# A change to a kernel

A Trainium2 kernel in raw Bass. Each change is traced through the code before it is run; then its result is given, and at the end why.

## The inputs

From the reference program:

~~~python
D_MODEL = 1024
BATCH = 1
SEQ = 512
DEPTH = 2
CHUNK = 64
RMS_EPS = 1e-6
DN_WIDTH = D_MODEL // 2
DN_DHEAD = 128
DN_HEADS = DN_WIDTH // DN_DHEAD
DN_CONV = 4
SA_WIDTH = D_MODEL // 4
SA_DHEAD = 64
SA_HEADS = SA_WIDTH // SA_DHEAD
SA_DKV = SA_DHEAD
IDX_HEADS = 4
IDX_DHEAD = 64
IDX_TOPK_MAX = 256
Q_BLOCK = 128
HG_WIDTH = D_MODEL // 4
HG_DHEAD = 64
HG_HEADS = HG_WIDTH // HG_DHEAD
D_MIX = DN_WIDTH + SA_WIDTH + HG_WIDTH
D_FF = 2816
FFN_CONV = 3
SPLIT_SIZES = (DN_WIDTH, DN_WIDTH, DN_WIDTH, DN_WIDTH, DN_HEADS, DN_HEADS,
               SA_WIDTH, SA_DKV, SA_DKV, IDX_HEADS * IDX_DHEAD, IDX_DHEAD, IDX_HEADS,
               HG_WIDTH, HG_WIDTH, HG_WIDTH, HG_WIDTH)
D_IN = sum(SPLIT_SIZES)
SPLIT_POINTS = tuple(int(p) for p in np.cumsum(SPLIT_SIZES)[:-1])
HEAD_DIM = 64
LRU_WIDTH = D_MODEL // 2
LRU_BLOCKS = LRU_WIDTH // HEAD_DIM
SB_HEADS = D_MODEL // 256
FOX_HEADS = D_MODEL // 256
SB_WIDTH = SB_HEADS * HEAD_DIM
CONV_WIDTH = 4
LRU_C = 8.0
def setup_inputs(seed=0):
    out = dict(first_inputs(seed))
    for name, value in second_inputs(seed + 1).items():
        if name != "x":
            out[name + "_2"] = value
    return out
def setup_inputs(seed=0):
    import zlib
    import numpy as np
    out = dict(_drawn_inputs(seed))
    spreads = {}
    factors = {'hg_lb': 7.337,
     'hg_norm': 2.996,
     'b_fgate_2': 34.216,
     'conv_b_2': 2.889,
     'b_rgate_2': 57.214,
     'b_igate_2': 32.888,
     'g_qk_2': 3.513}
    for name, (base, spread) in spreads.items():
        noise = np.random.default_rng([zlib.crc32(name.encode()), seed]).standard_normal(out[name].shape)
        drawn = base * np.exp(spread * noise) if base else spread * noise
        out[name] = __import__('jax').numpy.asarray(drawn.astype(out[name].dtype))
    for name, factor in factors.items():
        out[name] = (out[name] * factor).astype(out[name].dtype)
    return out
~~~

## The kernel

This version passes the check below. Parts that the changes do not touch are left out, as marked.

~~~python
from contextlib import ExitStack
import math
import numpy as np
import concourse.bass as bass
from concourse import mybir
ALU = mybir.AluOpType
ACT = mybir.ActivationFunctionType
F32 = mybir.dt.float32
FR = mybir.dt.float32r
U32 = mybir.dt.uint32
AX = mybir.AxisListType.X
ENGINES = ("pe", "act", "dve", "pool", "sp")
LOG_EXP, TANH = "natural_log_exp_and_others", ("sigmoid_and_others", "exp_and_others", "silu_and_others")
TABLES = {ACT.Exp: (LOG_EXP,), ACT.Ln: (LOG_EXP,), ACT.Tanh: TANH, ACT.Sigmoid: TANH[:1],
# ... lines 15 to 87 left out
class Step:
    def __init__(self, queue, issue, waits, cost, tables=None):
        self.queue, self.eng, self.issue, self.waits, self.cost, self.tables = queue, queue.eng, issue, waits, cost, tables
        self.sem, self.by, self.load, self.rests, self.n = None, 0, None, False, None
    def then_inc(self, sem, n):
        if n:
            value = self.queue.program.value
            value[sem] = value.get(sem, 0) + n
            self.sem, self.by = sem, n
            return sem, value[sem]
class Queue:
    def __init__(self, program, lane, eng):
        self.program, self.eng, self.sem, self.waits = program, eng, f"{lane}_{eng}", []
    def wait_ge(self, *pairs):
        self.waits += flat(list(pairs))
    def put(self, issue, cost, tables=None):
        s = Step(self, issue, self.waits, cost, tables)
        s.section = self.program.section
        self.waits = []
        self.program.steps.append(s)
# ... lines 108 to 123 left out
    def activation(self, out, x, func, **kw):
        tables = (kw.pop("table"),) if "table" in kw else TABLES.get(func)
        kw = {k: v for k, v in kw.items() if v is not None}
        cost = 60 + 0.88 * width(out) + 90 * ("scale" in kw and not isinstance(kw["scale"], float))
        return self.put(lambda e: e.activation(out, x, func, **kw), cost, tables)
# ... lines 129 to 156 left out
class Lane:
    def __init__(self, program, name):
        self.pe, self.act, self.dve, self.pool, self.sp = (Queue(program, name, e) for e in ENGINES)
def wide_zeros(program):
    return program.zeros[:, 0:1].to_broadcast([128, 128])
class Program:
    def __init__(self):
        self.lanes, self.steps, self.value = {}, [], {}
        self.zeros = self.spinner = self.section = None
# ... lines 166 to 175 left out
def graph(steps):
# ... lines 177 to 190 left out
    for s in steps:
        leads = LEADS.get(s.section, {})
        s.rank += leads.get(s.queue.sem.rsplit("_", 1)[0], 0.0) + leads.get(s.queue.sem, 0.0)
def schedule(steps, switch=1300.0, dma=2000.0, pace=0.9, floor=3300):
# ... lines 195 to 203 left out
    while left:
        t, e = min((clock[e] if ready[e] else max(clock[e], min(later[e])[0]), e)
                   for e in engines if ready[e] or later[e])
        if e == "pe":
            array.pass_to(t)
            if (alone or unfinished is not None) and not ready[e]:
                while array.behind(t, goal, 0.0):
                    out = min(alone.items())[1] if alone else unfinished
                    f = steps[0].queue.program.nothing(out, bool(alone), 512)
# ... lines 213 to 217 left out
                    f = steps[0].queue.program.nothing(out, bool(alone), n)
# ... lines 219 to 228 left out
        way = {**DEFAULT, **WAYS.get(steps[pick[1]].section, {})}
# ... lines 230 to 284 left out
        for sem, value in s.waits:
# ... lines 286 to 289 left out
        for sem, value in need.items():
# ... lines 291 to 297 left out
        self.ap, self.sem, self.free, self.full = ap, sem, [], None
# ... lines 299 to 610 left out
S = 512
# ... lines 612 to 673 left out
class Memory:
    def __init__(self, nc, ctx, A):
        self.nc, self.A, self.program = nc, A, Program()
# ... lines 677 to 687 left out
        self.eps = self.place("eps", [P, 4])
        self.spinner = self.program.spinner = self.ones = self.place("spinner", [P, P], FR)
        self.program.zeros = self.place("zeros", [P, 32], FR)
        self.acc = Slot(self.place("acc", [P, S]))
        self.stat = [Slot(self.place(f"stat{i}", [P, 12])) for i in range(2)]
# ... lines 693 to 719 left out
        self.ffn, self.modulate, self.output = self.lane("ffn"), self.lane("modulate"), self.lane("output")
# ... lines 721 to 726 left out
    def lane(self, name):
        return self.program.lane(name)
# ... lines 729 to 747 left out
def chunk(mem, src, cols, parts=None):
# ... lines 749 to 752 left out
    q.act.wait_ge(landed, w.free)
    w.hi_ready = q.act.activation(w.hi[:, 0:n], r.ap[:, 0:n], ACT.Copy).then_inc(q.act.sem, 1)
    q.dve.wait_ge(w.hi_ready)
    w.lo_ready = q.dve.tensor_tensor(w.lo[:, 0:n], r.ap[:, 0:n], w.hi[:, 0:n].bitcast(F32), ALU.subtract).then_inc(q.dve.sem, 1)
    r.free = [w.lo_ready]
    w.h = w.hi[:, 0:n].rearrange("p (k m) -> p k m", m=cols)
    w.l = w.lo[:, 0:n].rearrange("p (k m) -> p k m", m=cols)
    return w
def loads(mem, dram, cols, chunks, modulate):
    k = 0
    for n in chunks:
        w = chunk(mem, dram[:, k:k + n, :], cols)
        mem.due += 36 if modulate else 0
        if mem.due >= 65:
            mem.due -= 65
            next(mem.modulation, None)
        yield w, k, n
        k += n
def multiply(mem, w, j, out, xh, xl, x_ready, k, nk, free, inc):
    q = mem.dense
    q.pe.wait_ge(w.hi_ready, x_ready, free)
    q.pe.matmul(out, w.h[:, j, :], xh, start=k == 0, stop=False)
    q.pe.matmul(out, w.h[:, j, :], xl, start=False, stop=False)
    q.pe.wait_ge(w.lo_ready)
    return q.pe.matmul(out, w.l[:, j, :], xh, start=False, stop=k == nk - 1).then_inc(q.pe.sem, inc)
def product(mem, dram, cols, xh, xl, x_ready, bank, chunks=(8,), modulate=False):
    out, nk = bank.ap[0:cols, :], sum(chunks)
    for w, k0, n in loads(mem, dram, cols, chunks, modulate):
        for j in range(n):
            k = k0 + j
            done = multiply(mem, w, j, out, xh[:, k, :], xl[:, k, :], x_ready[k], k, nk, bank.free, 1 if j == n - 1 else 0)
        w.free = [done]
    return done
def together(mem, tiles, banks):
    ws = [chunk(mem, dram, P) for dram in tiles]
    for h, c in enumerate(HALVES):
        for k in range(NT):
            for w, b in zip(ws, banks):
                w.done = multiply(mem, w, k, b.ap[:, c], mem.hh[:, k, c], mem.hl[:, k, c], mem.h_ready[k][h], k, NT, b.free, int(h == 1 and k == NT - 1))
    for w in ws:
        w.free = [w.done]
    return [w.done for w in ws]
def mixed(mem, dram, spare):
    n = 3 + len(spare)
    ws = [chunk(mem, dram[i], P, spare[i - 3] if i > 2 else None) for i in range(n)]
    for k in range(NT):
        for w, b in zip(ws, mem.banks):
            w.done = multiply(mem, w, k, b.ap[:, :], mem.hh[:, k, :], mem.hl[:, k, :], mem.mix_ready[k], k, NT, b.free, int(k == NT - 1))
    for w in ws:
        w.free = [w.done]
    return [w.done for w in ws]
def split(mem):
    for t in mem.tmps + [mem.acc]:
        for half in t.half:
            half.free, half.full = list(t.free), t.full
def join(mem):
    for t in mem.tmps + [mem.acc]:
        t.free = [half.free for half in t.half]
def collect(q, acc, i, src, src_ready, tmp):
    t = tmp.next() if i else acc
    q.act.wait_ge(src_ready, t.free)
    squared = q.act.activation(t.ap[:, :], src, ACT.Square).then_inc(q.act.sem, 1)
    if i:
        q.dve.wait_ge(squared, acc.full)
        squared = q.dve.tensor_tensor(acc.ap[:, :], acc.ap[:, :], t.ap[:, :], ALU.add).then_inc(q.dve.sem, 1)
        t.free = [squared]
    acc.full = squared
def preload_ln(mem):
    q = mem.norm
    q.act.wait_ge(mem.eps_set)
    q.act.activation(mem.eps[:, 3:4], mem.eps[:, 2:3], ACT.Ln).then_inc(q.act.sem, 1)
def add_up(mem, q, t, ready, b, blocks, start, stop):
    for n, j in enumerate(blocks):
        q.pe.wait_ge(ready, mem.con_in, b.free)
        b.done = q.pe.matmul(b.ap[:, j:j + 1], t.ap[:, P * n:P * n + P], mem.k("ones", 1), start=start and n == 0, stop=stop and j == blocks[-1]).then_inc(q.pe.sem, 1)
    t.free = [b.done]
def square(mem, q, t, src, src_ready, b, blocks, start, stop):
    q.act.wait_ge(src_ready, t.free)
    squared = q.act.activation(t.ap[:, 0:P * len(blocks)], src, ACT.Square).then_inc(q.act.sem, 1)
    add_up(mem, q, t, squared, b, blocks, start, stop)
def rstd(mem, q, n, b, blocks, to, stat):
    a, z = blocks[0], blocks[-1] + 1
# ... lines 835 to 848 stand in the diff
    for j in blocks:
        q.pe.wait_ge(s, to.free)
        laid = q.pe.matmul(to.ap[:, P * j:P * j + P], r[:, j - a:j - a + 1].to_broadcast([P, P]), mem.k("ident"), start=True, stop=True).then_inc(q.pe.sem, 1)
    stat.free, to.free, to.laid = [laid], [], laid
    return to
def half_rstd(mem, h, b):
    return rstd(mem, mem.halves[h], D, b, (2 * h, 2 * h + 1), mem.banks[3 + h], mem.stat[h])
def rest(mem, b):
    q = mem.idle
    q.pe.wait_ge(b.free, mem.spinner_set)
    s = q.pe.matmul(b.ap[:, 0:32], wide_zeros(mem.program), mem.spinner[:, 0:32], start=True, stop=True)
    s.rests, s.bank = True, b.ap
    b.free = [s.then_inc(q.pe.sem, 1)]
def ahead(do, rest):
    do(0)
    for i in range(NT):
        if i < NT - 1:
            do(i + 1)
        rest(i)
def normed(mem, gain, shift=None, mod_ready=None):
    used = []
    for i in range(NT):
        mem.h_ready[i] = [None, None]
    for h, c in enumerate(HALVES):
        q, tmp, r, ts = mem.halves[h], Turn([t.half[h] for t in mem.tmps]), mem.r[h], {}
        def scale(i):
            t = ts[i] = tmp.next()
            q.dve.wait_ge(mem.x_ready[i][h], r.laid, t.free, mod_ready, mem.small_in)
            t.full = q.dve.scalar_tensor_tensor(t.ap[:, :], mem.x[:, i, c], gain(i), r.ap[:, c], ALU.mult, ALU.mult).then_inc(q.dve.sem, 1)
            r.free.append(t.full)
            used.append(t.full)
        def parts(i):
            t = ts[i]
            q.act.wait_ge(t.full)
            if shift is None:
                hi = q.act.activation(mem.hh[:, i, c], t.ap[:, :], ACT.Copy).then_inc(q.act.sem, 1)
                q.dve.wait_ge(hi)
                lo = q.dve.tensor_tensor(mem.hl[:, i, c], t.ap[:, :], mem.hh[:, i, c].bitcast(F32), ALU.subtract).then_inc(q.dve.sem, 1)
            else:
                hi = q.act.activation(mem.hh[:, i, c], t.ap[:, :], ACT.Identity, bias=shift(i)).then_inc(q.act.sem, 1)
                q.dve.wait_ge(hi)
                lo = q.dve.scalar_tensor_tensor(mem.hl[:, i, c], t.ap[:, :], shift(i), mem.hh[:, i, c].bitcast(F32), ALU.add, ALU.subtract).then_inc(q.dve.sem, 1)
            t.free = [lo]
            mem.h_ready[i][h] = [hi, lo]
        ahead(scale, parts)
    join(mem)
    return used
def post_norm(mem, m, m_ready):
    old = [list(r) for r in mem.x_ready]
    for h, c in enumerate(HALVES):
        q, tmp, r, scaled = mem.halves[h], Turn([t.half[h] for t in mem.tmps + [mem.acc]]), mem.r[h], {}
        def scale(i):
            two = m[:, i:i + 2, c]
            q.dve.wait_ge(m_ready[i][h], m_ready[i + 1][h], r.laid)
            scaled[i] = q.dve.tensor_tensor(two, two, r.ap[:, c].unsqueeze(1).to_broadcast([P, 2, 256]), ALU.mult).then_inc(q.dve.sem, 1)
            r.free.append(scaled[i])
        scale(0)
        for i in range(0, NT, 2):
            if i + 2 < NT:
                scale(i + 2)
            x = mem.x[:, i:i + 2, c]
            q.dve.wait_ge(scaled[i], old[i][h], old[i + 1][h])
            s = q.dve.tensor_tensor(x, x, m[:, i:i + 2, c], ALU.add).then_inc(q.dve.sem, 1)
            for k in (i, i + 1):
                mem.x_ready[k][h] = s
                square(mem, q, tmp.next(), mem.x[:, k, c], s, mem.banks[5], (2 * h, 2 * h + 1), k == 0, k == NT - 1)
        mem.r[h] = half_rstd(mem, h, mem.banks[5])
def start(mem):
    q, A, eps = mem.norm, mem.A, mem.eps
    mem.eps_set = []
    for n, v in enumerate((EPS, math.log(128.0 ** -0.5), 1.0)):
        mem.eps_set.append(q.pool.memset(eps[:, n:n + 1], v).then_inc(q.pool.sem, 1))
    one = q.pool.memset(mem.acc.ap[:, 0:P], 1.0).then_inc(q.pool.sem, 1)
    q.act.wait_ge(one)
    mem.spinner_set = q.act.activation(mem.spinner[:, :], mem.acc.ap[:, 0:P], ACT.Copy).then_inc(q.act.sem, 1)
    mem.acc.free = [mem.spinner_set]
    mem.spinner_set = [mem.spinner_set, q.pool.memset(mem.program.zeros[:, :].bitcast(F32), 0.0).then_inc(q.pool.sem, 1)]
    preload_ln(mem)
    w = mem.weights
    mem.x_ready = [[None, None] for _ in range(NT)]
# ... lines 929 to 934 left out
    mem.small_in = w.sp.dma_start(mem.small[:, :], A["small"]).then_inc("small_in", 16)
# ... lines 936 to 942 left out
        mem.r[h] = half_rstd(mem, h, b)
# ... lines 944 to 946 left out
    mem.con1_in = mem.weights.sp.dma_start(mem.con[:, 384:], mem.A["con"][:, 384:]).then_inc("con1_in", 16)
    q.act.wait_ge(mem.small_in, mem.h_ready[NT - 1])
    mem.c_ready = q.act.activation(mem.cact[:, :], mem.small[:, 2 * (W1 + W2):2 * (W1 + W2) + 8], ACT.Silu).then_inc(q.act.sem, 1)
# ... lines 950 to 973 left out
    mem.bounds = [[t[:, 16:18], t[:, 18:20], t[:, 20:22]], [t[:, 2:4], t[:, 4:6], t[:, 6:8]]]
    mem.bounds_ready = [rest, minus, least, first]
def up_geglu(mem, l):
    q, bank = mem.ffn, Turn(mem.banks[:5])
    first = together(mem, [mem.A["up1"][l, n] for n in range(3)], mem.banks[0:3])
    for f in range(NF):
        sides = []
        for side in range(2):
# ... lines 982 to 988 left out
            s = q.act.activation(t.ap[:, :], b.ap[:, :], ACT.Copy, scale=w(2)).then_inc(q.act.sem, 1)
# ... lines 990 to 1004 left out
        g.free, v.free = [lo], [s]
        mem.a_ready[f] = [hi, lo]
def up_swiglu(mem, l, j):
    q, bank = mem.ffn, Turn(mem.banks[:5])
# ... lines 1009 to 1011 left out
        done = [first.pop(0) if first else product(mem, mem.A["up2"][l, j, f * 2 + n], P, mem.hh, mem.hl, mem.h_ready, b, modulate=True)
                for n, b in enumerate((g, u))]
        q.act.wait_ge(done[0], t.free)
        s = q.act.activation(t.ap[:, :], g.ap[:, :], ACT.Silu).then_inc(q.act.sem, 1)
        g.free = [s]
        q.dve.wait_ge(s, done[1])
        s = q.dve.tensor_tensor(t.ap[:, :], u.ap[:, :], t.ap[:, :], ALU.mult).then_inc(q.dve.sem, 1)
        u.free = [s]
# ... lines 1020 to 1023 left out
        t.free = [lo]
        mem.a_ready[f] = [hi, lo]
def down(mem, dram, xh, xl, x_ready, chunks, take, halved=1, spare=None, norm=True):
    bank, modulate, whole = Turn(mem.banks[:5]), len(chunks) > 1, NT - halved
# ... lines 1028 to 1050 left out
def keep_m(mem, m, m_ready, gain):
    tmp = Turn(mem.tmps[:3])
    def take(i, b, done, h=None):
# ... lines 1054 to 1059 left out
        s = q.act.activation(m[:, i, c], b.ap[:, c], ACT.Copy, scale=gain(i)).then_inc(q.act.sem, 1)
        b.free = [s]
        m_ready[i] = [s, s] if h is None else [s, None] if h == 0 else [m_ready[i][0], s]
    return take
def add_x(mem, gain, mod_ready, last=False):
    tmp = Turn(mem.tmps[:3])
    def take(i, b, done, h=None):
# ... lines 1067 to 1069 left out
        b.free = [s]
# ... lines 1071 to 1084 left out
    q, done = mem.modulate, []
# ... lines 1086 to 1091 left out
        b.free = [done[-1]]
    mem.crow_ready, mem.crow_used = done, []
def modulation_steps(mem):
    q = mem.modulate
    for l in range(DEPTH):
# ... lines 1097 to 1107 left out
        q.dve.wait_ge(s)
        columns.append(q.dve.tensor_tensor(mem.mod[:, l, :], mem.mod[:, l, :], mem.p2(l, "b_ada", 0, 72), ALU.add).then_inc(q.dve.sem, 1))
        for j in range(3):
            gain, sc, gt = (mem.dmod[:, l, 2 * j, :], mem.mod[:, l, 24 * j + 8:24 * j + 16],
                            mem.mod[:, l, 24 * j + 16:24 * j + 24])
            q.dve.wait_ge(columns, mem.eps_set)
            s = q.dve.scalar_tensor_tensor(gain, sc, mem.eps[:, 2:3], mem.p2(l, "g_norm", 8 * j, 8), ALU.add, ALU.mult).then_inc(q.dve.sem, 1)
            half = (1.0, 1.0) if j == 1 else (0.5, 0.5)
            q.dve.wait_ge(columns)
            e = q.dve.tensor_scalar(mem.dmod[:, l, 2 * j + 1, :], gt, half[0], half[1], ALU.mult, ALU.add).then_inc(q.dve.sem, 1)
            mem.mod_ready[l][j] = [columns[-1], s, e]
        yield
def log1p(mem, q, out, e, w, z, wait):
    q.dve.wait_ge(wait)
    s = q.dve.tensor_scalar(w, e, 2.0, None, ALU.add).then_inc(q.dve.sem, 1)
    q.dve.wait_ge(s)
    s = q.dve.reciprocal(w, w).then_inc(q.dve.sem, 1)
    q.dve.wait_ge(s)
    s = q.dve.tensor_tensor(w, w, e, ALU.mult).then_inc(q.dve.sem, 1)
    q.dve.wait_ge(s)
    s = q.dve.tensor_tensor(z, w, w, ALU.mult).then_inc(q.dve.sem, 1)
    q.dve.wait_ge(s)
    s = q.dve.tensor_scalar(out, z, 1.0 / 17.0, None, ALU.mult).then_inc(q.dve.sem, 1)
    for k in range(7, 0, -1):
        q.dve.wait_ge(s)
        s = q.dve.scalar_tensor_tensor(out, out, 1.0 / (2 * k + 1), z, ALU.add, ALU.mult).then_inc(q.dve.sem, 1)
    q.dve.wait_ge(s)
    s = q.dve.scalar_tensor_tensor(out, out, 1.0, w, ALU.add, ALU.mult).then_inc(q.dve.sem, 1)
    q.dve.wait_ge(s)
    return q.dve.tensor_scalar(out, out, 2.0, None, ALU.mult).then_inc(q.dve.sem, 1)
def product_tok(mem, dram, bank):
    q = mem.dense
    ws = [chunk(mem, dram[:, 4 * k:4 * k + 4, :], 256) for k in range(2)]
    for half in range(2):
        b = bank.next()
        for u in range(2):
            t = 2 * half + u
            out = b.ap[:, 256 * u:256 * u + 256]
            for k in range(8):
                w, j = ws[k // 4], k % 4
                th, tl = mem.hh[:, k, P * t:P * t + P], mem.hl[:, k, P * t:P * t + P]
                q.pe.wait_ge(w.hi_ready, mem.h_ready[k], b.free)
                q.pe.matmul(out, th, w.h[:, j, :], start=k == 0, stop=False)
                q.pe.matmul(out, tl, w.h[:, j, :], start=False, stop=False)
                q.pe.wait_ge(w.lo_ready)
                done = q.pe.matmul(out, th, w.l[:, j, :], start=False, stop=k == 7).then_inc(q.pe.sem, 1 if k == 7 else 0)
        yield 2 * half, b, done
    for w in ws:
        w.free = [done]
def transposes(mem, q, b, blocks, wait):
    for n, x in enumerate(blocks):
        q.pe.wait_ge(wait, b.free)
        s = q.pe.transpose(b.ap[0:width(x), P * n:P * n + x.shape[0]], x, mem.k("ident")).then_inc(q.pe.sem, 1 if n == len(blocks) - 1 else 0)
    return s
def sum_squares(mem, q, y, y_ready, ones, b, t):
    q.act.wait_ge(y_ready, t.free)
    squared = q.act.activation(t.ap[:, :], y, ACT.Square).then_inc(q.act.sem, 1)
    q.pe.wait_ge(squared, b.free, mem.con_in)
    return q.pe.matmul(b.ap[:, :], ones, t.ap[:, :], start=True, stop=True).then_inc(q.pe.sem, 1)
def head_rstd(mem, q, y, y_ready, ones, n, b, t):
    summed = sum_squares(mem, q, y, y_ready, ones, b, t)
    q.act.wait_ge(summed)
    log = q.act.activation(t.ap[:, :], b.ap[:, :], ACT.Ln, bias=mem.eps[:, 0:1], scale=1.0 / n).then_inc(q.act.sem, 1)
    b.free, t.free = [log], []
    q.act.wait_ge(log)
    return q.act.activation(t.ap[:, :], t.ap[:, :], ACT.Exp, scale=-0.5).then_inc(q.act.sem, 1)
def to_mix(mem, q, i, y, y_ready, gain, r, r_ready, t, times=None, times_ready=None):
    q.dve.wait_ge(y_ready, r_ready, t.free)
    s = q.dve.scalar_tensor_tensor(t.ap[:, :], y, gain, r.ap[:, :], ALU.mult, ALU.mult).then_inc(q.dve.sem, 1)
    r.free.append(s)
    if times is not None:
        q.dve.wait_ge(s, times_ready)
        s = q.dve.tensor_tensor(t.ap[:, :], t.ap[:, :], times, ALU.mult).then_inc(q.dve.sem, 1)
    q.act.wait_ge(s, mem.projected)
    hi = q.act.activation(mem.hh[:, i, :], t.ap[:, :], ACT.Copy).then_inc(q.act.sem, 1)
    q.dve.wait_ge(hi)
    lo = q.dve.tensor_tensor(mem.hl[:, i, :], t.ap[:, :], mem.hh[:, i, :].bitcast(F32), ALU.subtract).then_inc(q.dve.sem, 1)
    t.free = [lo]
    mem.mix_ready[i] = [hi, lo]
def run(mem):
# ... lines 1188 to 1198 stand in the diff
        up_geglu(mem, l)
        down(mem, A["down1"][l], mem.ah, mem.al, mem.a_ready, (8, 7, 7), keep_m(mem, mem.m_ffn, m_ready, lambda i: mem.p1(l, "ffn_post", i)))
        post_norm(mem, mem.m_ffn, m_ready)
    for l in range(DEPTH):
        while mem.mod_ready[l][2] is None:
# ... lines 1204 to 1216 stand in the diff
                up_swiglu(mem, l, j // 2)
                down(mem, A["down2"][l, j // 2], mem.ah, mem.al, mem.a_ready, (8, 7, 7),
                          add_x(mem, gate, ready, l == 1 and j == 2), norm=l == 0 or j < 2)
    finish(mem)
def finish(mem):
    q = mem.output
    q.sp.wait_ge(mem.out_done)
    q.sp.end()
def layout1(mem, at):
    def put(name, shape, dtype=F32):
        nonlocal at
        t = mem.place(name, shape, dtype, at)
        at += (4 * int(np.prod(shape[1:])) + 31) // 32 * 32
        return t
    first = at
    mem.pairs = []
    for p in range(2):
        v = Slot()
        v.q = put(f"dq{p}", [P, 2, S])
        k_at = at
        v.k = put(f"dk{p}", [P, 2, S])
        v_at = at
        v.v = put(f"dv{p}", [P, 2, S])
        v.wk = mem.place(f"dwk{p}", [P, 2, S], F32, k_at)
        v.u0 = mem.place(f"du0{p}", [P, 2, 4, P], F32, v_at)
        v.kdec = put(f"dkd{p}", [P, 2, 4, P])
        v.qk = put(f"dqk{p}", [P, 8, 64])
        v.s = Turn([Slot(put(f"ds{p}{i}", [P, 2, P])) for i in range(2)])
        v.u = Turn([Slot(put(f"du{p}{i}", [P, 2, P])) for i in range(2)])
        if p == 0:
            mem.sz = mem.place("sz", [P, 4, S], F32, k_at)
        mem.pairs.append(v)
    b_at = at
    mem.bA, mem.bB, mem.bC, mem.bM, mem.bMT = (Slot(put(n, [P, 8, 64])) for n in ("bA", "bB", "bC", "bM", "bMT"))
    mem.bZ = mem.place("bZ", [P, 8, P], F32, b_at + 2048 * 3)
    mem.bV, mem.bK = Slot(put("bV", [P, 2, 4, P])), Slot(put("bK", [P, 2, 4, P]))
    mem.spare1 = [Slot(), Slot()]
    for i, w in enumerate(mem.spare1):
        w.hi, w.lo = (mem.place(f"w{n}1{i}", [P, 1024], FR, b_at + 8192 * i + 4096 * (n == "l")) for n in "hl")
    mem.av = mem.place("av", [P, 5, 64], F32, at)
    at += 1024
    mem.gs = put("gs", [P, 308])
    mem.qi, mem.ki = put("qi", [P, 4, S]), put("ki", [P, S])
    mem.ysa = mem.qi.rearrange("p (t x) s -> p t x s", x=2)[:, :, 0, :]
    mem.score = [put("b0", [P, P])] + [put(f"score{i}", [P, P * (i + 1)]) for i in range(1, 4)]
    mem.logit = [Slot(put(f"logit{i}", [P, S])) for i in range(2)]
    mem.apt = Slot(put("apt", [P, S]))
    mem.ast = [Slot(put(f"ast{i}", [P, 8])) for i in range(6)]
    mem.hq, mem.hk, mem.hb, mem.hg = (mem.place(n, [P, 2, S], F32, 16512 + 4096 * i) for i, n in enumerate(("hq", "hk", "hb", "hg")))
    mem.hi, mem.hw = put("hi", [P, 4, 256]), mem.place("hw", [P, 4, 2, 64], F32, 229344 - 4096)
    mem.he, mem.ht = mem.acc, Turn([mem.mod_sum, Slot(put("ht", [P, S]))])
    mem.ha, mem.hkd = Slot(put("ha", [P, 8, 64])), Slot(put("hkd", [P, 4, P]))
    mem.hs = Slot(put("hs", [P, 64, 7]))
    mem.hgl = put("hgl", [P, 2, 8])
    assert at <= 229344 - 4096, at
    mem.m_mix = mem.place("m_mix", [P, NT, S], F32, first)
def mixer1(mem, l):
    A, B, tmps = mem.A, mem.banks, mem.tmps
    before = list(mem.x_ready)
    mem.high.free, mem.mod_sum.free = list(mem.crow_used), list(mem.crow_used)
    x_free = normed(mem, lambda i: mem.p1(l, "mix_pre", i))
    parked = [None] * NT
    if l:
        for i in range(NT):
            q = mem.output
            q.sp.wait_ge(mem.x_ready[i])
            parked[i] = q.sp.dma_start(A["out"][:, i, :], mem.x[:, i, :]).then_inc(f"park{i}", 16)
    x_free += parked
    mem.padded = []
    q = mem.lane("padding")
    q.pool.wait_ge(before)
    mem.padded.append(q.pool.memset(mem.qi[:, :, :], 0.0).then_inc(q.pool.sem, 1))
    for v in mem.pairs:
        for u in v.u.slots:
            q.pool.wait_ge(before)
            u.free = [q.pool.memset(u.ap[:, :, :], 0.0).then_inc(q.pool.sem, 1)]
    dense = Turn(B[0:2])
    tiles, first = A["in1"][l], (21, 16, 17)
    projections = together(mem, [tiles[u] for u in first], (B[0], B[1], B[7]))
    early = {u: (b, done) for u, b, done in zip(first, (B[0], B[1], B[7]), projections)}
# ... lines 1297 to 1303 left out
        done = product(mem, tiles[u], P, mem.hh, mem.hl, mem.h_ready, b)
# ... lines 1305 to 1317 left out
    def gates():
        q, t = mem.lane("gates"), tmps[0]
        b, done = project(21)
# ... lines 1321 to 1326 left out
        b.free = [k1, k2, rows]
        b = B[2]
        turned = transposes(mem, q, b, [t.ap[:, P * j:P * j + P] for j in range(4)], rows)
        t.free = [turned]
# ... lines 1331 to 1337 left out
        s = q.act.activation(g4["beta"], bj[:, :, 4:8], ACT.Exp, scale=-1.0).then_inc(q.act.sem, 1)
        b.free = [wi, x, s]
# ... lines 1340 to 1348 left out
        s = q.act.activation(G["e"], G["e"], ACT.Exp, scale=-1.0).then_inc(q.act.sem, 1)
# ... lines 1350 to 1370 left out
        b.free = [last]
# ... lines 1372 to 1380 left out
    def dn_project(p):
        q, v, d = mem.lane("dn_in"), mem.pairs[p], {}
        to = v.q, v.k, v.v
        def conv(kind, e):
# ... lines 1385 to 1389 left out
            s = q.act.activation(y, b.ap[:, :], ACT.Copy, scale=w(3)).then_inc(q.act.sem, 1)
# ... lines 1391 to 1397 left out
        def unit(kind, e):
# ... lines 1399 to 1401 left out
            log = q.act.activation(t.ap[:, :], b.ap[:, :], ACT.Ln, bias=mem.eps[:, 0:1]).then_inc(q.act.sem, 1)
            b.free = [log]
            q.act.wait_ge(log)
            inverse = q.act.activation(t.ap[:, :], t.ap[:, :], ACT.Exp, scale=-0.5, bias=mem.eps[:, 1:2] if kind == 0 else None).then_inc(q.act.sem, 1)
# ... lines 1406 to 1462 left out
        b.free = [M]
# ... lines 1464 to 1467 left out
        b.free = [r["qk"]]
# ... lines 1469 to 1482 left out
        b.free = [MT]
# ... lines 1484 to 1488 left out
        bM.free = [xs, MT]
# ... lines 1490 to 1524 left out
        X.free, Y.free, apart = [mx], [yz], []
# ... lines 1526 to 1571 left out
        Z.free = apart
        bM.free = bMT.free = [m, m2]
        bV.free, bK.free = [m], [m2]
# ... lines 1575 to 1643 left out
    def heads(q, i, b, done, free, scale=None):
        ready = []
        for x in range(2):
            rows = slice(64 * x, 64 * x + 64)
            q.act.wait_ge(done, free)
            ready.append(q.act.activation(mem.qi[rows, 2 * i + x, :], b.ap[rows, :], ACT.Copy, scale=scale).then_inc(q.act.sem, 1))
        return ready
    def dsa_choose(gt):
# ... lines 1652 to 1656 left out
        s, stat, used = {}, {}, []
        for i in (3, 2, 1):
            n, score, stat[i] = P * (i + 1), mem.score[i], mem.ast[i]
# ... lines 1660 to 1677 left out
        for _ in range(TOP // 8):
            for i in (3, 2, 1):
                score, st = mem.score[i][:, 0:P * (i + 1)], stat[i]
# ... lines 1681 to 1700 left out
        b, done = project(20)
# ... lines 1702 to 1707 left out
        b.free = [k1, k2, rows]
        b = B[6]
        m = transposes(mem, q, b, [t.ap[:, P * j:P * j + P] for j in range(4)], rows)
        t.free = [m]
# ... lines 1712 to 1715 left out
        b.free = v_ready
        return q_ready, [k1, k2], v_ready
    def dsa_attend(chosen, ready):
        q_ready, k_ready, v_ready = ready
        done, pt, stat, multiplied = [], mem.apt, Turn(mem.ast), {}
        pairs = mem.av.rearrange("p k d -> p (k d)")
        def logits(i, h):
            n, q = P * (i + 1), mem.lane(f"dsa{h % 2}")
            b, L, st = dsa.next(), logit.next(), stat.next()
# ... lines 1725 to 1732 left out
            s = q.act.activation(L.ap[:, 0:n], L.ap[:, 0:n], ACT.Exp, bias=st.ap[:, 0:1], accum_out=st.ap[:, 1:2]).then_inc(q.act.sem, 1)
# ... lines 1734 to 1757 left out
        before = None
# ... lines 1759 to 1766 left out
    def hg_project(wait):
        q, d, tmp = mem.lane("hg_in"), {}, Turn(tmps[2:4])
        for i in range(2):
# ... lines 1770 to 1782 left out
            log = q.act.activation(t.ap[:, :], t.ap[:, :], ACT.Ln, bias=least, scale=rest).then_inc(q.act.sem, 1)
# ... lines 1784 to 1796 left out
        for t0, b, done in product_tok(mem, A["in1i"][l], dense):
# ... lines 1798 to 1824 left out
        t.free = [m]
        q.act.wait_ge(m, KD.free)
        kd = q.act.activation(KD.ap[:, :, :], b.ap[:, :].rearrange("p (j x) -> p j x", j=4), ACT.Copy).then_inc(q.act.sem, 1)
        b.free = [kd]
# ... lines 1829 to 1838 left out
        KD.free = [m]
# ... lines 1840 to 1844 left out
        t.free, b.free = [states], [states]
# ... lines 1846 to 1856 left out
        b.free = [a]
# ... lines 1858 to 1897 left out
        t.free, AT.free, SN.free = [m], [m], [m]
        q.act.wait_ge(m, s, e2)
        y = q.act.activation(mem.hb[:, ti, :], b.ap[:, :], ACT.Copy).then_inc(q.act.sem, 1)
        b.free = [y]
# ... lines 1902 to 1920 left out
    mem.projected = list(projections)
    mem.mix_ready = [None] * NT
# ... lines 1923 to 1936 left out
        mem.x_ready[i] = [q.sp.dma_start(mem.x[:, i, :], A["out" if l else "x"][:, i, :]).then_inc(f"x_back{i}", 16)] * 2
    m_ready = [[None, None] for _ in range(NT)]
    for w in mem.spare1:
        w.free = [b.free for b in (mem.bA, mem.bB, mem.bC, mem.bM, mem.bMT, mem.bV, mem.bK)]
# ... lines 1941 to 1956 left out
    mem.ntri, mem.nones, mem.sel = small("ntri", [P, P], FR), small("nones", [P, P], FR), small("sel", [P, 4], FR)
    mem.lsm, mem.ftm, mem.g8 = small("lsm", [P, 40]), small("ftm", [P, 16]), small("g8", [P, 2])
    mem.wr, mem.wi = put("wr", [P, 4, P]), put("wi", [P, 4, P])
    mem.lru = Turn([Slot() for i in range(2)])
    mem.spare2 = [Slot(), Slot()]
# ... lines 1962 to 1964 left out
    mem.ylru = put("ylru", [P, 4, S])
    mem.sq, mem.sk = put("sbq", [P, 2, S]), put("sbk", [P, 4, S])
    mem.sv, mem.fv = put("sbv", [P, 4, 256]), put("fxv", [P, 4, 256])
    mem.ssl = mem.place("ssl", [P, 1280], FR, at)
    mem.ssp, mem.sw = Slot(put("ssp", [P, 1280])), Slot(put("sw", [P, 1280]))
    mem.ssh = put("ssh", [P, 1280], FR)
    mem.fq, mem.fk = put("fxq", [P, 4, S]), put("fxk", [P, 2, S])
    mem.ysb, mem.yfx = (x.rearrange("p (t x) s -> p t x s", x=2)[:, :, 0, :] for x in (mem.sk, mem.fq))
    mem.nfb = put("nfb", [P, 4, S])
    mem.frow = mem.place("frow", [P, 4, S], F32, at)
    mem.both = mem.place("both", [P, S], FR, at + 2 * 4 * S)
    mem.fl = Turn([Slot(put(f"fl{i}", [P, S])) for i in range(3)])
    mem.fpt = Turn([Slot(put(f"fpt{i}", [P, S])) for i in range(2)])
    mem.fst = Turn([Slot(put(f"fst{i}", [P, 4])) for i in range(6)])
def mixer2(mem, l, gate, mod_ready):
    A, B, tmps = mem.A, mem.banks, mem.tmps
    before = list(mem.x_ready)
    mem.high.free, mem.mod_sum.free = list(mem.crow_used), list(mem.crow_used)
# ... lines 1983 to 1990 left out
        mem.con2_in = q.sp.dma_start(mem.con2, A["con2"]).then_inc("con2_in", 16)
        mem.rounded = []
# ... lines 1993 to 1998 left out
    mem.padded = []
# ... lines 2000 to 2011 left out
    s = q.act.activation(t[:, 0:4], t[:, 0:4], ACT.Exp, scale=-1.0).then_inc(q.act.sem, 1)
# ... lines 2013 to 2025 left out
        done = product(mem, tiles[u] if dram is None else dram, cols, mem.hh, mem.hl, mem.h_ready, b)
        projections.append(done)
        return b, done
    def sb_project():
        q, d = mem.lane("sb_in"), {}
        for i in range(2):
            b, done = project(8 + i)
            q.act.wait_ge(done)
            d[0, i] = q.act.activation(mem.sq[:, i, :], b.ap[:, :], ACT.Copy, scale=0.125).then_inc(q.act.sem, 1)
# ... lines 2035 to 2046 left out
        for t0, b, done in product_tok(mem, src, dense):
# ... lines 2048 to 2071 left out
    def fox_gates():
        q, t = mem.lane("fox_gates"), late
        b, done = project(0, 4, A["in2f"][l])
        x, e, w, z = (mem.frow[0:4, i, :] for i in range(4))
        q.act.wait_ge(done)
        s0 = q.act.activation(x, b.ap[0:4, :], ACT.Identity, bias=mem.p2(l, "fgate")[0:4, :]).then_inc(q.act.sem, 1)
        b.free = [s0]
# ... lines 2079 to 2081 left out
        s = q.act.activation(e, e, ACT.Exp, scale=-1.0).then_inc(q.act.sem, 1)
# ... lines 2083 to 2086 left out
        t.free = [s]
# ... lines 2088 to 2095 left out
        b.free = [columns]
        both = mem.both[0:64, :]
# ... lines 2098 to 2111 left out
    def fox_attention(ready, v_ready, columns, rows):
        done, b, bo = [], B[5], B[6]
        for t in mem.fl.slots + mem.fpt.slots:
            t.free = rows
        def logits(ti, hp, i):
# ... lines 2117 to 2129 left out
            s = q.act.activation(L.ap[:, 0:n], L.ap[:, 0:n], ACT.Exp, bias=st.ap[:, 0:1], accum_out=st.ap[:, 1:2]).then_inc(q.act.sem, 1)
# ... lines 2131 to 2153 left out
        before, sums, multiplied = None, [], []
# ... lines 2155 to 2163 left out
    def sb_attention(ready, v_ready, columns, rows):
        done, banks, bo, tmp, start = [], Turn(B[2:4]), B[4], Turn(tmps[0:2]), [0, 512, 896, 1152]
        sp, w = mem.ssp, mem.sw
        for ti in range(2):
            for hp in range(2):
                h, lo = 2 * ti + hp, 64 * hp
                sp_ready, w_ready, used, multiplied = [None] * 4, [None] * 4, [], []
                for i in (3, 2, 1, 0):
# ... lines 2172 to 2180 left out
                    s = q.act.activation(t.ap[:, 0:n], t.ap[:, 0:n], ACT.Exp, scale=-1.0).then_inc(q.act.sem, 1)
                    q.act.wait_ge(s)
                    s = q.act.activation(t.ap[:, 0:n], t.ap[:, 0:n], ACT.Ln, bias=mem.eps[:, 2:3]).then_inc(q.act.sem, 1)
# ... lines 2184 to 2215 left out
    def lru():
        done, raw, gated = [], [], []
# ... lines 2218 to 2227 left out
        def run(pair):
            lanes, Ls, iu, th, a, m2 = {}, {}, {}, {}, {}, {}
            for ti in pair:
# ... lines 2231 to 2234 left out
                s = q.act.activation(L.u[:, :], b.ap[:, :], ACT.Identity, bias=mem.p2(l, "conv_b", ti), scale=w(3)).then_inc(q.act.sem, 1)
# ... lines 2236 to 2241 left out
                for dst, wt, bias in ((L.r, mem.wr, "b_r"), (L.i, mem.wi, "b_i")):
# ... lines 2243 to 2246 left out
                    gate.append(q.act.activation(dst[:, :], b.ap[:, :], ACT.Sigmoid, bias=mem.p2(l, bias, ti)).then_inc(q.act.sem, 1))
# ... lines 2248 to 2251 left out
                th[ti] = q.act.activation(L.t[:, :], L.r[:, :], ACT.Tanh, scale=mem.lsm[:, 20 + ti:21 + ti]).then_inc(q.act.sem, 1)
            if not raw:
                gates()
            for ti in pair:
                q, L = lanes[ti], Ls[ti]
                q.act.wait_ge([th[t] for t in pair])
                a[ti] = q.act.activation(L.a[:, :], L.r[:, :], ACT.Exp, scale=mem.lsm[:, 20 + ti:21 + ti]).then_inc(q.act.sem, 1)
# ... lines 2259 to 2262 left out
            for ti in pair:
                q, L = lanes[ti], Ls[ti]
                q.act.wait_ge([m2[t] for t in pair])
                s = q.act.activation(L.r[:, :], L.r[:, :], ACT.Sqrt, scale=-1.0).then_inc(q.act.sem, 1)
# ... lines 2267 to 2283 left out
    mem.projected = list(projections)
    y_sb = sb_attention(qk_s, v_s, columns, rows)
    y_fx = fox_attention(qk_f, v_f, columns, rows)
    mem.mix_ready = [None] * NT
    tmp = Turn(tmps[:3])
    for y, ready, i0, n in ((mem.ylru, y_lru, 0, 4), (mem.ysb, y_sb, 4, 2), (mem.yfx, y_fx, 6, 2)):
# ... lines 2290 to 2293 left out
        r = rstd(mem, mem.norm, P * n, B[7], range(4), B[7], mem.stat[0])
# ... lines 2295 to 2297 left out
        w.free = list(L.free)
    rest(mem, B[6])
    down(mem, A["out2"][l], mem.hh, mem.hl, mem.mix_ready, (8,), add_x(mem, gate, mod_ready), 3, mem.spare2)
def program(nc, x, small, con, con2, in1, in1i, out1, up1, down1, ada, up2, down2, in2, in2f, in2v, rg, ig, out2, out):
    A = dict(x=x, small=small, con=con, con2=con2, in1=in1, in1i=in1i, out1=out1, up1=up1, down1=down1, ada=ada,
             up2=up2, down2=down2, in2=in2, in2f=in2f, in2v=in2v, rg=rg, ig=ig, out2=out2, out=out)
    with ExitStack() as ctx:
        mem = Memory(nc, ctx, A)
        run(mem)
        queues = interleave(mem.program.steps)
        sems = {n: ctx.enter_context(nc.semaphore(f"s_{n}")) for n in sorted(mem.program.value)}
# ... lines 2309 to 2391 left out
def kernel(**inputs):
# ... lines 2393 to 2404 left out
    program(nc, *args)
# ... lines 2406 to 2408 left out
~~~

## The check

Each version is built for the chip and then run in the instruction-level simulator with its race detector on. The run must end, and the outputs must be finite and agree with the reference within bounds. A version can fail by a data race, a semaphore race, a deadlock, NaN or inf, wrong values, a read of memory that it has not written, or a refusal by the build. The simulator fills memory that was never written with NaN and refuses most reads of bytes that still belong to an earlier tile.

## Change 1, to the kernel above

~~~diff
--- before.py
+++ after.py
@@ -835,14 +835,14 @@
     u, r, y = (stat.ap[:, 4 * i + a:4 * i + z] for i in range(3))
     q.dve.wait_ge(b.done, stat.free)
     mean = q.dve.tensor_scalar(u, b.ap[:, a:z], 1.0 / n, EPS, ALU.mult, ALU.add).then_inc(q.dve.sem, 1)
-    b.free = [mean]
-    q.act.wait_ge(mean)
-    s = q.act.activation(r, u, ACT.Ln).then_inc(q.act.sem, 1)
+    q.act.wait_ge(b.done, stat.free, mem.eps_set)
+    s = q.act.activation(r, b.ap[:, a:z], ACT.Ln, bias=mem.eps[:, 0:1], scale=1.0 / n).then_inc(q.act.sem, 1)
+    b.free = [mean, s]
     q.act.wait_ge(s)
     s = q.act.activation(r, r, ACT.Exp, scale=-0.5).then_inc(q.act.sem, 1)
     q.dve.wait_ge(s)
     s = q.dve.tensor_tensor(y, r, r, ALU.mult).then_inc(q.dve.sem, 1)
-    q.dve.wait_ge(s)
+    q.dve.wait_ge(s, mean)
     s = q.dve.scalar_tensor_tensor(y, y, -0.5, u, ALU.mult, ALU.mult).then_inc(q.dve.sem, 1)
     q.dve.wait_ge(s)
     s = q.dve.scalar_tensor_tensor(r, y, 1.5, r, ALU.add, ALU.mult).then_inc(q.dve.sem, 1)
@@ -1188,11 +1188,12 @@
     A = mem.A
     mem.modulation = modulation_steps(mem)
     mem.out_done = []
+    mem.program.section = "start", 0
     start(mem)
     for l in range(DEPTH):
         mem.program.section = "first", l
         mixer1(mem, l)
-        mem.program.section = None
+        mem.program.section = "ffn", l
         m_ready = [[None, None] for _ in range(NT)]
         spread_condition(mem)
         normed(mem, lambda i: mem.p1(l, "ffn_pre", i))
@@ -1204,13 +1205,14 @@
             next(mem.modulation, None)
         for j in range(3):
             ready = mem.mod_ready[l][j]
+            if j != 1:
+                mem.program.section = "swiglu", 2 * l + j // 2
             normed(mem, lambda i: mem.dmod[:, l, 2 * j, i:i + 1], lambda i: mem.mod[:, l, 24 * j + i:24 * j + i + 1],
                         ready)
             gate = lambda i: mem.dmod[:, l, 2 * j + 1, i:i + 1]
             if j == 1:
                 mem.program.section = "second", l
                 mixer2(mem, l, gate, ready)
-                mem.program.section = None
             else:
                 if j and not l:
                     spread_condition(mem)
~~~

### Trace

1. The diff, hunk by hunk.
   - `rstd`: ACT's `Ln` now reads the PSUM columns `b.ap[:, a:z]` directly, with `bias=mem.eps[:, 0:1]` and `scale=1.0 / n`, instead of SBUF `u`. Its waits become `b.done, stat.free, mem.eps_set`.
   - `rstd`: `b.free` becomes `[mean, s]`, and the DVE step that reads `u` now waits on `s, mean`.
   - `run`: the section `None` becomes `("start", 0)` before `start`, and `("ffn", l)` after `mixer1`.
   - `run`: the section becomes `("swiglu", 2 * l + j // 2)` before `normed` for j = 0 and 2. The reset to `None` after `mixer2` goes.
   - No buffer, tag or shape is added.

2. Values and operands of the new `Ln`. The old path formed u = b/n + EPS on DVE and took ln(u). The new one takes ln(b·(1/n) + eps[:, 0]). `start` fills column 0 by `enumerate((EPS, math.log(128.0 ** -0.5), 1.0))`, so column 0 is EPS. The Trainium skill's ScalarE page gives func(scale·in + bias), with an immediate scale and a [128,1] pointer bias allowed and the operand in SBUF or PSUM. The input is fp32, 128 partitions by 2 columns in a half call, and 128 by 4 in the `mixer2` call. `Exp` with scale -0.5 then gives the same seed, and the DVE correction still uses `u`. `Ln` and `Exp` both map to `LOG_EXP`. `head_rstd` already has this form, `activation(t.ap[:, :], b.ap[:, :], ACT.Ln, bias=mem.eps[:, 0:1], scale=1.0 / n)`, so the builder takes it. The operand is legal and the result differs only by rounding.

3. Is `eps` written before the first read? `start` appends the semaphore value of each pool memset of `eps` to `mem.eps_set` before any call of `half_rstd`. The new wait includes the whole list, and `wait_ge` flattens lists. `preload_ln` writes only `eps[:, 3:4]`, which does not overlap column 0. The wait on `mem.eps_set` answers it.

4. The removed wait. Formerly `q.act.wait_ge(mean)` carried `b.done` and `stat.free` to ACT through DVE. Both now appear in ACT's own wait. What does ACT overwrite? `r` is `stat.ap[:, 4 + a:4 + z]`. For h = 0 that is columns 4 and 5, and for h = 1 columns 6 and 7 of another slot, `mem.stat[h]`. The previous readers of `r` are the `laid` matmuls, which also follow the last DVE write. They set `stat.free = [laid]`, the last increment. Matmuls start and complete in program order by the Trainium skill's TensorE page, so the last covers the first. No write to `r` runs early.

5. DVE's use of `u`. `mean` writes `u` after `b.done` and `stat.free`. `y = r*r` waits for `Exp`, which no longer implies `mean`. The line `q.dve.wait_ge(s, mean)` covers the next step's read of `u`. `mean`'s overwrite of `u` on the next call sits behind `stat.free`, and `laid` depends on the final DVE step, which follows the read of `u`. Both directions are ordered.

6. Freeing the bank. At `b.free = [mean, s]` the name `s` is the `Ln` increment, since `Exp` rebinds it only later. `then_inc` returns a fresh tuple, so the stored value stays the `Ln` value. Run `post_norm` by hand: half 0 adds up k = 0..7 into `banks[5]` columns 0 and 1, then `half_rstd(mem, 0, ...)` leaves `b.free` as its DVE and ACT readers. Half 1's first `add_up` matmul on columns 2 and 3 waits `b.free`, so PE writes the bank only after both readers. Its middle (k = 4) and last (k = 7, with `stop`) squares carry the same wait.

7. The call at the end of `mixer2` has source and target both `B[7]`: `rstd(mem, mem.norm, P * n, B[7], range(4), B[7], mem.stat[0])`. The four `laid` matmuls overwrite columns 0 to 511, including the sums in columns 0 to 3. They wait `s` (the final DVE step, itself behind `Ln`) and `to.free`, which is `[mean, s]` because `to` is `b`. `to.free = []` is set only after the loop. No sum is overwritten before it is read.

8. Can DVE and ACT read the bank together? `mean` (DVE) and `Ln` (ACT) both wait only `b.done` and `stat.free`, and nothing orders them. They read the same columns in all four quadrants. On silicon the Trainium skill's PSUM page counts this as a collision: ScalarE-read with VectorE-read on one bank × quadrant raised the error in measurement. Memory contents cannot differ by the order of two reads, so a detector of conflicting accesses with at least one write would accept it. Whether this simulator flags read against read is not shown. Some banks in the printed code have several readers, such as `b.free = [wi, x, s]`, but the engines and waits of `wi` and `x` are left out. This stays the open risk.

9. Semaphores. `mean` and the later DVE steps increment the lane's DVE semaphore in code order, and `Ln` and `Exp` its ACT semaphore. Each queue's count of increments is the same as before: DVE four, ACT two. Values are taken in `then_inc` as the code runs, on a name made from lane and engine, so no new source joins a semaphore.

10. Deadlock. The new edges are `b.done`, `stat.free` and `mem.eps_set` → `Ln`, `Ln` → next writers of `b`, and `mean` → the third DVE step. All point forward in code order, so the graph keeps a topological order.

11. Sections. `put` stores `s.section`. Lookups are `LEADS.get(s.section, {})` and `WAYS.get(steps[pick[1]].section, {})`, both with a default, and the tuples are hashable like `("first", l)`. The values are ("swiglu", 0) to ("swiglu", 3). For j = 1, `normed` stays in the j = 0 section, `mixer2` gets ("second", l), and j = 2 sets swiglu before its own `normed`. At l = 1, `run` sets the section of `mixer1` anew. The lookups affect rank and choice; the explicit waits still decide correctness. The entries of `LEADS` and `WAYS`, and most of `schedule` and `interleave`, are left out.

12. Weighing. Every write-related order that the diff touches has a printed wait. The riskiest new access is ACT's `Ln` read of `b` beside DVE's `mean`. Against PE, `b.free = [mean, s]` covers it. Against DVE it is read with read, unordered, and would be met as a bank conflict if the detector counts that. The hidden scheduler is a smaller risk. A pass is the likelier forecast, with a PSUM bank conflict as the alternative.

Verdict before the run: it passes the check (chance of passing: 73 in 100).

### Result

The version failed with a data race.

~~~text
PsumBankConflict: PSUM bank conflict (core 0): DVE READ(bank7) and the earlier Activation READ(bank7) both use PSUM bank 7, partitions 0-31, and nothing orders them: the earlier instruction is Activation instruction #17 and engine DVE is only synchronized with Activation instructions through #14.
Prior Instruction I-28762 : ACT Activation wait:S[s_norm_a_pe]>=4 out=[dt.float32@stat0_60_set+4:[[12, 128], [1, 2]]] in=[dt.float32@bank7_set:[[512, 128], [1, 2]], dt.float32@eps_56_set:[[4, 128], [1, 1]], 0.0009765625, 0] func=ActivationFunctionType.Ln  update:S[s_norm_a_act]++1
Current Instruction I-22408 : DVE TensorScalarPtr wait:S[s_norm_a_pe]>=4 out=[dt.float32@stat0_60_set:[[12, 128], [1, 2]]] in=[dt.float32@bank7_set:[[512, 128], [1, 2]], 0.0009765625, 0.000001] op0=AluOpType.mult reverse0=False op1=AluOpType.add reverse1=False apply_transpose=False is_tensor_scalar_addr=False is_scalar_tensor_tensor=False is_tensor_tensor_scan=False negate_second_output=False  update:S[s_norm_a_dve]++1
~~~

## Trying a fix

Step 8 found it: Activation's `Ln` (instruction #17) and DVE's `mean` both read bank7 after only `s_norm_a_pe` >= 4, while DVE is synchronized through Activation #14. `Ln` must finish before `mean`; `b.free` on `Ln` also orders it after earlier readers where two halves share a bank.

~~~diff
--- before.py
+++ after.py
@@ -834,8 +834,8 @@
     a, z = blocks[0], blocks[-1] + 1
     u, r, y = (stat.ap[:, 4 * i + a:4 * i + z] for i in range(3))
-    q.dve.wait_ge(b.done, stat.free)
+    q.act.wait_ge(b.done, b.free, stat.free, mem.eps_set)
+    s = q.act.activation(r, b.ap[:, a:z], ACT.Ln, bias=mem.eps[:, 0:1], scale=1.0 / n).then_inc(q.act.sem, 1)
+    q.dve.wait_ge(b.done, stat.free, s)
     mean = q.dve.tensor_scalar(u, b.ap[:, a:z], 1.0 / n, EPS, ALU.mult, ALU.add).then_inc(q.dve.sem, 1)
-    q.act.wait_ge(b.done, stat.free, mem.eps_set)
-    s = q.act.activation(r, b.ap[:, a:z], ACT.Ln, bias=mem.eps[:, 0:1], scale=1.0 / n).then_inc(q.act.sem, 1)
     b.free = [mean, s]
     q.act.wait_ge(s)
~~~

`mean` now waits for the `Ln` increment, so the two reads of one call cannot meet, and `Ln` stays directly on PSUM. `Ln` also waits `b.free`, which covers a preceding half's `mean` on the same bank. All edges point backward in code order, and no increment or buffer is added. The remaining risk is a left-out caller that reads a shared bank in another order, or the effect of the new sections on the left-out scheduler. Chance of passing: 82 in 100.

The patched version passed the check.

The run confirms that waiting for `Ln` before `mean` cures the fault in the check (the patched version was not run on a chip). The try's "`Ln` must finish before `mean`" is stricter than the rule: `mean` before `Ln` would keep the two reads apart as well. The overlap of the two reads is given up; `Ln` stays on PSUM. The added `b.free` wait was not tested alone and rests on a guess at left-out callers: in printed `post_norm`, `add_up` already waits on `b.free` before the sums that `Ln` reads. No other printed place needs mending.

## Why change 1 failed

The deciding rule is on the Trainium skill's PSUM page: two engines on one bank × quadrant at once collide, ScalarE-read with VectorE-read included, and colliding readers mostly get wrong data. Before the change `q.act.wait_ge(mean)` and the SBUF operand `u` kept ACT off the bank. On a chip the two reads can overlap, since one PE increment releases both, and a collision there raises the error; the version was not run on one.

The trace in hindsight. Step 8 found the exact pair, "`mean` (DVE) and `Ln` (ACT) both wait only `b.done` and `stat.free`, and nothing orders them", and cited the rule that condemns it. It then went wrong at "a detector of conflicting accesses with at least one write would accept it". That limit was assumed, and the run refutes it for this check. The argument from memory contents does not apply, because the hazard is simultaneous access to one RAM, not the order of contents.

The two wait lines in `rstd`, with the PSUM page's rule, were enough to see the fault before the run. Step 12 carried the error into the weighing: it left the pair to whether the detector counts reads, although the page counts them.

Step 6's finding that `b.free = [mean, s]` holds PE back for both readers stands, and the patched version keeps that line. It orders neither reader against the other.

To carry over. When a change moves an operand from SBUF to PSUM so that a second engine reads a bank, look for waits that order the two readers, directly or through another engine, wherever they share a quadrant of the bank; sharing the producer's semaphore and both being reads does not make the pair safe.
